# A change to a kernel

A Trainium2 kernel in Tile. Each change is traced through the code before it is run; then its result is given, and at the end why.

## The inputs

From the reference program:

~~~python
D_MODEL = 1024
BATCH = 1
SEQ = 512
DEPTH = 1
HG_WIDTH = D_MODEL // 2
HG_HEAD_DIM = 128
HG_HEADS = HG_WIDTH // HG_HEAD_DIM
ML_WIDTH = D_MODEL - HG_WIDTH
ML_V_DIM = 128
ML_HEADS = ML_WIDTH // ML_V_DIM
ML_QK_DIM = ML_V_DIM // 2
D_MIX = HG_WIDTH + ML_WIDTH
CONV_WIDTH = 4
D_FF = 2816
CHUNK = 64
EPS = 1e-6
SPLIT_SIZES = (HG_WIDTH, HG_WIDTH, HG_WIDTH, HG_WIDTH,
               ML_HEADS * ML_QK_DIM, ML_HEADS * ML_QK_DIM,
               ML_WIDTH, ML_WIDTH,
               ML_HEADS, ML_HEADS)
D_IN = 4 * HG_WIDTH + 2 * ML_HEADS * ML_QK_DIM + 2 * ML_WIDTH + 2 * ML_HEADS
kernel_name = "hymba_hgrn2_mlstm_macaron_sandwich"
_drawn_inputs = setup_inputs
def setup_inputs(seed: int = 0) -> dict:
    key = jax.random.key(seed)
    ks = jax.random.split(key, 16)
    nrm = jax.random.normal
    gate_bias = jnp.concatenate([
        0.1 * nrm(ks[8], (DEPTH, ML_HEADS)),
        jnp.linspace(3.0, 6.0, ML_HEADS)[None, :] + 0.1 * nrm(ks[9], (DEPTH, ML_HEADS))], axis=-1)
    return {
        "x": nrm(ks[0], (BATCH, SEQ, D_MODEL), jnp.float32),
        "norm_pre": 1.0 + 0.05 * nrm(ks[1], (DEPTH, 3, D_MODEL)),
        "norm_post": 1.0 + 0.05 * nrm(ks[2], (DEPTH, 3, D_MODEL)),
        "ffn1_w_in": nrm(ks[3], (DEPTH, D_MODEL, 2 * D_FF)) * D_MODEL ** -0.5,
        "ffn1_w_out": nrm(ks[4], (DEPTH, D_FF, D_MODEL)) * D_FF ** -0.5,
        "w_mix_in": nrm(ks[5], (DEPTH, D_MODEL, D_IN)) * D_MODEL ** -0.5,
        "conv_w": nrm(ks[6], (DEPTH, CONV_WIDTH, 2 * ML_HEADS * ML_QK_DIM)) * CONV_WIDTH ** -0.5,
        "conv_b": 0.02 * nrm(ks[7], (DEPTH, 2 * ML_HEADS * ML_QK_DIM)),
        "mlstm_gate_bias": gate_bias,
        "hgrn_lb_logits": 0.5 * nrm(ks[10], (DEPTH + 1, HG_WIDTH)),
        "hgrn_norm": 1.0 + 0.05 * nrm(ks[11], (DEPTH, HG_WIDTH)),
        "mlstm_norm": 1.0 + 0.05 * nrm(ks[12], (DEPTH, ML_WIDTH)),
        "w_mix_out": nrm(ks[13], (DEPTH, D_MIX, D_MODEL)) * D_MIX ** -0.5,
        "ffn2_w_in": nrm(ks[14], (DEPTH, D_MODEL, 2 * D_FF)) * D_MODEL ** -0.5,
        "ffn2_w_out": nrm(ks[15], (DEPTH, D_FF, D_MODEL)) * D_FF ** -0.5,
    }
def setup_inputs(seed=0):
    import zlib
    import numpy as np
    out = dict(_drawn_inputs(seed))
    spreads = {}
    factors = {'conv_b': 4.876}
    for name, (base, spread) in spreads.items():
        noise = np.random.default_rng([zlib.crc32(name.encode()), seed]).standard_normal(out[name].shape)
        drawn = base * np.exp(spread * noise) if base else spread * noise
        out[name] = __import__('jax').numpy.asarray(drawn.astype(out[name].dtype))
    for name, factor in factors.items():
        out[name] = (out[name] * factor).astype(out[name].dtype)
    return out
~~~

## The kernel

This version passes the check below. Parts that the changes do not touch are left out, as marked.

~~~python
from collections import deque
from contextlib import ExitStack, contextmanager
import concourse.bass as bass
import concourse.tile as tile
from concourse import mybir
from concourse.masks import make_identity
F32 = mybir.dt.float32
F32R = mybir.dt.float32r
AF = mybir.ActivationFunctionType
ALU = mybir.AluOpType
PSUM = bass.MemoryType.PSUM
P = 128
T = 512
D = 1024
FF = 2816
NT = T // P
ND = D // P
NF = FF // P
EPS = 1e-6
RAW, WBUF, PAD, LATE, FAR = 3, 4, 128, 112, 64
PAIRS = NF // 2
EARLY = 2
HALF = T // 2
KH = ND // 2
FILL = (15, 12, 2, 2)
NH = 4
W = 512
HQ, HF, HI, HG, MQ, MV, MO, MG = 0, 512, 1024, 1536, 2048, 2560, 3072, 3584
LEVELS = (1, 64, 32, 16, 8, 4, 2)
TINY = 1e-37
OUT = {
    "f1": ("p0 p1 k3 p5 p6 k4 p7 p8 p10 b2 p9", "r9 b2 p0 k3 p1 k4 p10 p5 p6 p7 p8", 4),
    "f2": ("p0 p1 k3 p5 p6 k4 p7 p8 p10 b2 p9", "r9 b2 p0 k3 p1 k4 p10 p5 p6 p7 p8", 4),
}
I32 = mybir.dt.int32
HEAD = 3
HEADS = [("c1", 0), ("c3", 0), ("c2", 0), ("c4", 0), ("p1", 1), ("e1", 0), ("e3", 0)]
HEADS += [("e2", 0), ("p1", 2), ("p2", 1), ("e4", 0), ("p2", 2)]
ORDER = HEADS + [(p, 1) for p in ("p7", "p5", "p3", "p6")] + [("p5", 2), ("p7", 2), ("p3", 2), ("p4", 1), ("p6", 2)]
for _t in range(HEAD, PAIRS):
    if _t == HEAD:
        ORDER += [("p1", _t), ("p3", _t), ("p5", _t), ("p4", _t - 1)] + [(p, _t) for p in ("p7", "p6", "p2")]
    else:
        ORDER += [("p1", _t), ("p4", _t - 1)] + [(p, _t) for p in ("p3", "p5", "p7", "p6", "p2")]
class Load:
    def __init__(self, key, src, a, b, ring="raw", depth=3, ahead=3, group=None):
        self.key, self.src, self.a, self.b, self.ring, self.depth, self.ahead = key, src, a, b, ring, depth, ahead
        self.group = group
class Item:
    def __init__(self, key, loads, rows=None, adds=(), dst=None, then=None, late=None, defer=False, apart=False):
        self.apart = apart
# ... lines 52 to 54 left out
class Layer:
    def __init__(self, ctx, tc, aps):
# ... lines 57 to 63 left out
        self.wt, self.free, self.slot = None, deque(range(WBUF)), {}
        self.ident = self.cp.tile([P, P], F32, name="ident")
        make_identity(nc, self.ident)
        self.nhalf = self.cp.tile([P, 8], F32, name="nhalf")
        nc.gpsimd.memset(self.nhalf, -0.5)
        self.xs = self.cp.tile([P, NT, D], F32, name="xs")
        x = self.xt = self.cp.tile([P, 8 * D + PAD], F32R, name="xq")
        self.at = (0, 2 * D + PAD, 4 * D + PAD, 6 * D + PAD)
        self.xq = [x[:, o : o + 2 * D].rearrange("p (b k t) -> p b k t", b=2, k=KH) for o in self.at]
        self.x0 = tuple(x[:, o : o + D].rearrange("p (k t) -> p k t", k=KH) for o in (0, D + 16))
        self.prm = self.cp.tile([P, 36], F32, name="prm")
    def name(self, s):
        self.uid += 1
        return f"{s}_{self.uid}"
    def ps(self):
        return self.psp.tile([P, 512], F32, tag="ps", bufs=8, name=self.name("ps"))
    def col(self, n=1):
        return self.sp.tile([P, n], F32, tag=f"col{n}", bufs={1: 12}.get(n, 4), name=self.name("col"))
    def gain(self, tag, row):
        g = self.cp.tile([P, D], F32, tag=tag, bufs=1, name=self.name(tag))
        self.nc.sync.dma_start(g, row.broadcast_to([P, D]))
        return g
    def gain_pe(self, tag, row):
        nc = self.nc
        g = self.cp.tile([P, D], F32, tag=tag, bufs=1, name=self.name(tag))
        r = self.hf[0:1, 14:16, :].rearrange("p a t -> p (a t)")
        nc.sync.dma_start(r, row)
        one = self.st("one", P)[:1]
        nc.gpsimd.memset(one, 1.0)
        self.spare = self.ps()
        self.spin(2)
        for h in range(2):
            ps = self.ps()
            v = slice(512 * h, 512 * h + 512)
            nc.tensor.matmul(ps, one, r[:, v], start=True, stop=True)
            nc.vector.tensor_copy(g[:, v], ps)
        return g
    def spin(self, n):
        for _ in range(n):
            self.nc.tensor.matmul(self.spare[:, :P], self.ident, self.ident, start=True, stop=True)
    def mm3(self, ps, sh, sl, mh, ml, start, stop, **kw):
        mm = self.nc.tensor.matmul
        mm(ps, sh, mh, start=start, stop=False, **kw)
        mm(ps, sh, ml, start=False, stop=False, **kw)
        mm(ps, sl, mh, start=False, stop=stop, **kw)
    def xop(self, k, part, t0, t1):
        if t1 - t0 == T:
            one, two = self.at[k // KH], self.at[2 + k // KH]
            whole = self.xt[:, one:]
            step = list(whole.ap)[0]
            return bass.AP(whole.tensor, whole.offset + part * D + k % KH * HALF, [list(step), [two - one, 2], [1, HALF]])
        q = self.xq[2 * (t0 // HALF) + k // KH]
        return q[:, part, k % KH, t0 % HALF : (t1 - 1) % HALF + 1]
    def weights(self, items):
# ... lines 118 to 120 left out
        for n, it in enumerate(self.items):
# ... lines 122 to 129 left out
        for ld in order:
            ring = rings.setdefault(ld.ring, [])
            before = ring[-ld.depth] if len(ring) >= ld.depth else None
            at = -1 if before is None else users[before.key][-1]
            ats[ld] = max(at, users[ld.key][0] - ld.ahead, ats[ring[-1]] if ring else -1)
            ring.append(ld)
            if ld.group is not None:
                latest[ld.group] = max(latest.get(ld.group, -1), at)
        for ld in order:
            self.due.setdefault(ats[ld] if ld.group is None else latest[ld.group], []).append(ld)
# ... lines 140 to 158 left out
    def split(self):
        nc = self.nc
        it = self.items.popleft()
        raw = self.raw[it.key]
        _, a, b = raw.shape
        if it.dst:
            w = it.dst()
        else:
            if self.wt is None:
                self.wt = self.wp.tile([P, (2 * D + 128) * WBUF], F32R, name="w")
            n = self.free.popleft()
            o = PAD + (2 * D + 128) * n - 16 * (it.late if it.late is not None else b == 512)
            w = self.wt[:, o : o + 2 * D].rearrange("p (b k t) -> p b k t", b=2, k=a)
            if it.apart:
                w = tuple(self.wt[:, v : v + D].rearrange("p (k t) -> p k t", k=a) for v in (o, o + D + 16))
            self.slot[id(w)] = n, w
        hi, lo = self.both(w)
        self.ready.append((w, it.dst is not None))
        rows = it.rows
        if rows is None:
            yield from self.cast(hi, lo, raw, it.defer)
        else:
            for j in range(a):
                nc.scalar.activation(hi[:, j], raw[:, j], AF.Copy, scale=rows[:, j : j + 1])
            yield
            for j in range(a):
                nc.vector.scalar_tensor_tensor(
                    lo[:, j], raw[:, j], rows[:, j : j + 1], hi[:, j].bitcast(F32), op0=ALU.mult, op1=ALU.subtract
                )
        with self.behind(*self.hold):
            for out, other in it.adds:
                o, c = self.raw[out], self.raw[other]
                nc.gpsimd.tensor_tensor(o, o, c, op=ALU.add)
        if it.then:
            it.then(raw)
        self.load_due(self.done)
        self.done += 1
        yield
    def cast(self, hi, lo, src, defer=False):
        nc = self.nc
        late, self.pend = self.pend, ()
        steps = [
# ... lines 201 to 214 left out
    def both(self, w):
        return w if isinstance(w, tuple) else (w[:, 0], w[:, 1])
# ... lines 217 to 233 left out
    def rpow(self, ss, a, b):
        nc = self.nc
        n = ss.shape[1]
        m, r = self.col(n), self.col(n)
        nc.gpsimd.tensor_scalar(m, ss, a, b, op0=ALU.mult, op1=ALU.add)
        nc.gpsimd.tensor_tensor(r, m, self.nhalf[:, :n], op=ALU.pow)
# ... lines 240 to 246 left out
    def two(self, dst, i, src):
        v = slice((i % 2) * P, (i % 2 + 1) * P)
# ... lines 249 to 253 left out
    def part(self, i, h, src):
        pv = self.turn(src, h)
        v = slice(i * P, (i + 1) * P)
        hi, lo = (q[:, :, v] for q in self.left["p2" if h else "p1"])
# ... lines 258 to 264 left out
    def sums(self, i, src):
        nc = self.nc
        v = slice((i % 2) * P, (i % 2 + 1) * P)
# ... lines 268 to 271 left out
        p1, p0 = self.turn(src, 1), self.turn(src, 0)
        a22 = self.hf[:, 10 + i, :].rearrange("p (c t) -> p c t", c=KH)
        s1, s2, s3, s4 = self.left["e1"], self.sq[2], self.sq[1], self.sq[0]
        a21, two = self.left["e1"], self.left["e2"]
        hi(a21, p0)
        hi(two, p1)
        nc.scalar.copy(a22, p1)
        lo(a21, p0)
        self.lowed = lo(two, p1)
        yield
        sub(p1, p0, a22)
        sub(p0, f[0], p0)
        hi(s3, p0)
        lo(s3, p0)
        yield
        sub(p0, f[0], p1)
        hi(s1, p1)
        lo(s1, p1)
        yield
        hi(s2, p0)
        sub(p1, f[1], p0)
        lo(s2, p0)
        yield
        hi(s4, p1)
        lo(s4, p1)
        yield
    def to_s(self, i, src):
        if i < 2:
            for h in range(2):
                g = self.part(i, h, src)
                for _ in range(3):
                    next(g)
                self.copies.append(g)
        else:
            self.gs.append(self.sums(i, src))
            next(self.gs[-1])
    def junk(self):
        return self.sp.tile([P, 512], F32, tag="junk", bufs=1, name=self.name("junk"))
    def rms(self, halves, scale=1.0):
        nc = self.nc
        s2 = 1.0 / (scale * scale)
        b = s2 * EPS
        for h in range(2):
            ss, m = self.col(), self.col()
            self.square = nc.scalar.activation(self.junk(), halves[h], AF.Square, accum_out=ss)
            nc.gpsimd.tensor_scalar(m, ss, s2 / D, b, op0=ALU.mult, op1=ALU.add)
            b = m
            yield m
        r = self.col()
        self.pow = nc.gpsimd.tensor_tensor(r, b, self.nhalf[:, :1], op=ALU.pow)
        yield r
    def pre(self, i, g):
        nc = self.nc
        x = self.xs[:, i, :]
        *_, r = self.rms([x[:, :512], x[:, 512:]])
        xn = self.xn_tile(i)
        for h in range(2):
            v = slice(512 * h, 512 * h + 512)
# ... lines 330 to 332 left out
    def post0(self, ps, g, scale):
        y = self.st("y")
        parts = [ps]
        rms = self.rms(parts, scale)
        self.mean = next(rms)
        self.nc.vector.tensor_tensor(y, ps, g[:, :512], op=ALU.mult)
        return y, parts, rms
    def post1(self, i, y, parts, rms, ps, g):
        nc = self.nc
        parts.append(ps)
        next(rms)
        nc.vector.tensor_tensor(ps, ps, g[:, 512:], op=ALU.mult)
        r = next(rms)
        for h, v in enumerate((y, ps)):
            x = self.xs[:, i, 512 * h : 512 * h + 512]
            added = nc.vector.scalar_tensor_tensor(x, v, r, x, op0=ALU.mult, op1=ALU.add)
        self.added = [self.square, added]
    @contextmanager
    def behind(self, *instructions):
        with ExitStack() as stack:
            for i in instructions:
                stack.enter_context(self.tc.issue_after(i.ins))
            yield
    def last(self, mm, ys, acc, g, after, trans, head):
        for i in range(NT):
            for left in mm(i):
                if i == NT - 1 and left == 2:
                    trans(i - 2)
            self.post1(i, *ys[i], acc[i], g)
            after(i)
            if i == 2:
                trans(0)
        head(trans)
    def in_mm(self, ps, w, t0, t1):
        hs = [(t, t + HALF) for t in range(t0, t1, HALF)]
        for k in range(ND):
            self.in_k(ps, w, k, hs)
    def in_k(self, ps, w, k, hs):
        mm = self.nc.tensor.matmul
        for n, (a, b) in enumerate(((0, 0), (0, 1), (1, 0))):
            for m, (u0, u1) in enumerate(hs):
                mm(
                    self.cols(ps, u0, u1), self.both(w)[a][:, k, :], self.xop(k, b, u0, u1),
                    start=k + n + m == 0, stop=k == ND - 1 and n == 2, skip_group_check=True,
# ... lines 377 to 379 left out
    def head_mm(self, w):
        ps = self.ps()
        for m, (a, b) in enumerate(((0, 0), (1, 0), (0, 1))):
            for k in range(ND):
                self.nc.tensor.matmul(
                    ps[:, :HALF], self.both(w)[a][:, k, :], self.xop(k, b, 0, HALF), start=m + k == 0, stop=m == 2 and k == ND - 1
                )
        self.head.append((w, ps))
    def border(self, one, steps, ys, acc, g, gain):
        nc = self.nc
        go = lambda f: next(f, None)
        self.head, xn, pts = [], {}, {}
        posts = [self.post_steps(i, *ys[i], acc[i], g) for i in range(NT)]
        pres = []
        gp = gain()
        def deal(i):
            for j, m in steps[i]:
                one(j, m)
# ... lines 398 to 400 left out
        def scaled(i):
            xn[i] = next(pres[i])
        def turned(i):
            pts[i] = [self.turn(xn[i], h) for h in range(2)]
        v = lambda i: slice((i % 2) * P, (i % 2 + 1) * P)
# ... lines 406 to 412 left out
        deal(0)
        for _ in range(3):
            go(posts[0])
        squares(0)
        deal(1)
        go(posts[1])
        go(posts[1])
        scaled(0)
        go(posts[1])
        squares(1)
        for m in range(4):
            one(2, m)
        turned(0)
        go(posts[2])
        go(posts[2])
        scaled(1)
        go(posts[2])
        high(0)
        for m in range(3):
            one(3, m)
# ... lines 433 to 436 left out
        one(3, 3)
        low(1)
        go(posts[3])
        scaled(2)
        go(posts[3])
        go(posts[3])
        self.head_mm(self.pull(False))
        turned(2)
        w2, w3 = self.split(), self.split()
# ... lines 446 to 449 left out
        for w in (w2, w3):
            for _ in w:
# ... lines 452 to 461 left out
    def post_steps(self, i, y, parts, rms, ps, g):
        parts.append(ps)
        next(rms)
        r = next(rms)
        yield
        self.nc.vector.tensor_tensor(ps, ps, g[:, 512:], op=ALU.mult)
        yield
        for h, v in enumerate((y, ps)):
            x = self.xs[:, i, 512 * h : 512 * h + 512]
            self.nc.vector.scalar_tensor_tensor(x, v, r, x, op0=ALU.mult, op1=ALU.add)
        yield
    def pre_steps(self, i, g):
        x = self.xs[:, i, :]
        *_, r = self.rms([x[:, :512], x[:, 512:]])
        yield
        xn = self.xn_tile(i)
        for h in range(2):
            v = slice(512 * h, 512 * h + 512)
            self.nc.vector.scalar_tensor_tensor(xn[:, v], x[:, v], r, g[:, v], op0=ALU.mult, op1=ALU.mult)
        yield xn
    def xn_tile(self, i):
        if i % 2:
            return self.hf[:, 16:18, :].rearrange("p a t -> p (a t)")
        return self.sp.tile([P, D], F32, tag="xn", bufs=1, name=self.name("xn"))
    def open_ffn(self, ctx):
        hp = self.hpool = ctx.enter_context(self.tc.tile_pool(name=self.name("hp"), bufs=1))
        self.hf = hp.tile([P, NF, T], F32, name=self.name("hf"))
        self.xf = [self.hf[:, j : j + 2, :].rearrange("p a (b t) -> p (a b) t", t=HALF) for j in (NF - 4, NF - 2)]
        sq = [hp.tile([P, 2 * D + PAD], F32R, tag="s", bufs=3, name=self.name("sq")) for _ in range(3)]
        hp.tile([P, 64], F32, name=self.name("pad"))
        self.sq = [self.place(t, KH, True) for t in sq]
        self.sq = [self.both(x) for x in self.sq]
        xq = [self.x0] + [self.both(x) for x in self.xq[1:]]
        part = lambda t, o: t[:, o : o + D].rearrange("p (k t) -> p k t", k=KH)
        self.stay = [(part(t, FAR), part(t, D + FAR)) for t in sq]
        self.left = {"p1": xq[0], "p2": xq[1], "p4": xq[3], "p5": xq[2], "p6": self.sq[2], "p7": self.sq[1], "p3": self.sq[0]}
        self.left.update({"c1": xq[0], "c2": xq[1], "c3": xq[0], "c4": xq[1]})
        self.left.update({"e1": xq[2], "e2": xq[3], "e3": xq[2], "e4": xq[3]})
        self.gs, self.held, self.copies = [], {}, []
        self.hs, self.bank, self.later, self.u, self.q, self.had = deque(), {}, deque(), {}, {}, set()
    def prod(self, p, t, feed=True):
        w, left = self.held.pop("c" + p[1]) if p[0] == "e" else self.pull(feed), self.left[p]
# ... lines 504 to 506 left out
        ps = self.bank[into, t] = self.bank.get((into, t)) or self.ps()
# ... lines 508 to 520 left out
    def half(self, t, n):
        return self.hf[:, 2 * t : 2 * t + 2, HALF * n : HALF * (n + 1)]
    def two_by(self, ps):
        return ps.rearrange("p (a t) -> p a t", a=2)
    def after(self, p, t):
# ... lines 526 to 530 left out
        elif p in ("c4", "e4"):
# ... lines 532 to 542 left out
        elif p == "p5":
            u = self.u[t] = self.st("u")
            tt(self.two_by(u), self.two_by(bank["p5", t]), h1, ALU.subtract)
        elif p == "p6":
            u = self.u.pop(t)
            q = self.q[t] = self.st("q")
            tt(q, bank["p6", t], u, ALU.add)
            tt(h1, self.two_by(q), self.two_by(bank["p7", t]), ALU.subtract)
        if p in ("p6", "p3") and {("p6", t), ("p3", t)} <= had:
            tt(bank["p3", t], self.q.pop(t), bank["p3", t], ALU.add)
        if p in ("p6", "p3", "p2") and {("p6", t), ("p3", t), ("p2", t)} <= had:
# ... lines 554 to 557 left out
    def holes(self):
        for _ in range(4):
            self.ps()
    def ffn_head(self, trans):
        norm, seen = self.normed, self.col()
# ... lines 563 to 565 left out
        with self.behind(*self.added):
            for _ in range(2):
                self.full_split()
        with self.behind(*norm):
            for g in self.copies:
                next(g)
            for _ in range(2):
                self.full_split()
        S = lambda: [next(g) for g in self.gs]
        then = {("e1", 0): S, ("e3", 0): S, ("e2", 0): S, ("e4", 0): S}
        for n, (p, t) in enumerate(HEADS):
# ... lines 577 to 581 left out
            self.after(p, t)
            if n == 0:
                with self.behind(*norm):
                    trans(2)
            elif n == 2:
                trans(3)
            elif (p, t) in then:
# ... lines 589 to 591 left out
    def start(self, norm, xn):
        norm(0)
        norm(1)
        q = [[self.part(i, h, xn[i]) for h in range(2)] for i in range(2)]
        step = lambda *gs: [next(g) for g in gs]
# ... lines 597 to 599 left out
        split = self.split()
        step(q[1][0], q[1][1])
        next(split)
        step(q[1][0])
        next(split)
        step(q[0][0], q[1][0])
        head = deque(HEADS)
        def prod():
            p, t = head.popleft()
            self.prod(p, t, False)
            return lambda: self.after(p, t)
# ... lines 611 to 656 left out
    def full_split(self):
        for _ in self.split():
            pass
    def ffn_in(self):
        for p, t in ORDER[len(HEADS) :]:
            self.feed()
            self.lag()
            self.prod(p, t)
            self.after(p, t)
            if t == PAIRS - 1 and p in ("p7", "p6"):
                self.hs.append(self.h_tile(len(self.hs)))
        self.feed()
        self.lag()
    def h_place(self):
        return self.place(self.hpool.tile([P, 2 * D + PAD], F32R, tag="s", bufs=3, name=self.name("hs")), 2, True)
    def h_tile(self, k2, dst=None, defer=False):
        t = self.h_place() if dst is None else dst
        for _ in self.cast(t[:, 0], t[:, 1], self.hf[:, 2 * k2 : 2 * k2 + 2, :], defer):
            pass
        return t
    def ffn_out(self, gpost_row, scale, after, trans, head):
        name = "f1" if head else "f2"
        LAST = OUT[name][2]
        seq = [(h, k2, kind) for h in range(2) for _, k2, kind in self.outs(name, h)]
        hs = self.hs
        for _ in range(len(hs)):
            hs.append((hs.popleft(), None))
        made = [len(hs)]
        flat = lambda q: q.rearrange("p b k t -> p b (k t)").rearrange("p b (k t) -> p b k t", k=2)
        kept, homes = {}, deque(flat(q) for q in self.xq)
        def more(n):
            while made[0] < min(n, len(seq)):
                h, k2, kind = seq[made[0]]
                if kind == "k" and k2 not in kept:
                    kept[k2] = self.h_tile(k2, homes.popleft()), self.s_tile(k2, homes.popleft())
                elif kind == "s" or kind == "b" and k2 not in kept:
                    kept[k2] = self.h_tile(k2), self.s_tile(k2)
                elif kind == "p":
                    kept[k2] = self.h_tile(k2, flat(self.xq[3]) if made[0] == len(seq) - 1 else None), None
                hs.append(kept[k2])
                made[0] += 1
        def out_mm(ps, w, h, i, first=False, stop=False):
            for kk in range(2):
                s = slice(i * P, (i + 1) * P)
                self.mm3(ps, h[:, 0, kk, s], h[:, 1, kk, s], w[:, 0, kk, :], w[:, 1, kk, :], first and kk == 0, stop and kk == 1, skip_group_check=True)
        def seven(acc, sums, begun, w, wt, h, hs_, stop):
            tok = lambda q, t: slice(HALF * q + P * t, HALF * q + P * (t + 1))
            col = lambda q: slice(HALF * q, HALF * (q + 1))
            w, wt = self.both(w), self.both(wt)
            first = ((1, h, 0, 0, w, 0, 0), (2, h, 1, 0, w, 1, 0), (3, hs_, 1, 0, w, 1, 1))
            then = ((5, hs_, 1, 1, wt, 0, 0), (6, hs_, 0, 0, wt, 1, 1), (7, hs_, 0, 1, wt, 0, 1), (4, h, 1, 1, wt, 1, 0))
            steps = [(f, 0, 1, t) for f in first for t in range(2)]
            steps += [(f, x, 0, t) for f in first for t in range(2) for x in range(2)]
            steps += [(f, x, y, t) for f in then for t in range(2) for x, y in ((0, 0), (0, 1), (1, 0))]
            last = {(f[0], t): n for n, (f, _, _, t) in enumerate(steps)}
            for n, ((p, a, ka, qa, b, kb, qb), x, y, t) in enumerate(steps):
                out = sums[p][:, col(t)] if p in sums else acc[2 * (p == 4) + t][:, col(p == 3)]
                self.nc.tensor.matmul(
                    out, a[:, x, ka, tok(qa, t)], b[y][:, kb, col(qb)],
                    start=p in sums and p not in begun, stop=stop and last[p, t] == n, skip_group_check=True,
                )
                begun.add(p)
        def gather(sums, pairs):
            x, y = (self.hf[:, 2 * k : 2 * k + 2, :].rearrange("p t (c v) -> p t c v", c=2) for k in pairs)
            u = self.sp.tile([P, D], F32, tag="xn", bufs=1, name=self.name("u2"))[:, :512]
            two = lambda t: t.rearrange("p (t v) -> p t v", t=2)
            self.flush()
            self.nc.scalar.copy(x[:, :, 0], two(sums[1]))
            add(two(u), two(sums[6]), x[:, :, 0])
            add(x[:, :, 1], two(sums[5]), two(u))
            add(y[:, :, 0], two(sums[7]), two(u))
            add(y[:, :, 1], two(sums[5]), y[:, :, 0])
            return [t[:, i].rearrange("p c v -> p (c v)") for t in (x, y) for i in range(2)]
        add = lambda out, a, b: self.nc.vector.tensor_tensor(out, a, b, op=ALU.add)
        g = self.gain("gpost", gpost_row)
        ys = []
        n = 0
        with self.tc.manual_schedule():
            for half in range(2):
                sums = {p: self.ps() for p in (1, 5, 6, 7)} if half else None
                acc = [self.ps() for _ in range(NT)]
                sums = sums or {p: self.ps() for p in (1, 5, 6, 7)}
                todo = self.outs(name, half)[: -LAST if half else None]
                begun, terms = set(), None
                fast = [k2 for _, k2, kind in todo if kind in "kbs"]
                for m, k2, kind in todo:
                    more(n + 2)
                    w = self.pull()
                    wt = self.pull() if kind in "kbs" else None
                    more(n + 3)
                    h, hs_ = hs.popleft()
                    if kind in "pr":
                        for i in range(NT):
                            out_mm(acc[i], w, h, i, m == 0, m == PAIRS - 1 or (half == 1 and i >= (2 if head else 3) and m == todo[-1][0]))
                    else:
# ... lines 752 to 758 stand in the diff
                        self.prod("p4", PAIRS - 1)
                    elif n == 2:
                        self.after("p4", PAIRS - 1)
                    self.lag()
                if half == 0:
                    self.flush()
# ... lines 765 to 772 stand in the diff
            ws = []
            for k2 in range(PAIRS - LAST, PAIRS):
                ws.append((k2, self.pull()))
# ... lines 776 to 784 stand in the diff
            out_mm(acc[j], w, hs[m][0], j, False, m == LAST - 1)
            if m == LAST - 1 and j < (2 if head else 3):
                add(acc[j], acc[j], terms[j])
            if j == NT - 1:
                self.drop(w)
        if head:
# ... lines 791 to 842 stand in the diff
            store(i, o, n)
    def fill(self, n):
        for _ in range(n):
            while self.jobs:
                try:
                    next(self.jobs[0])
                    break
                except StopIteration:
                    self.jobs.popleft()
    def until(self, name):
        while name not in self.got:
            self.fill(1)
    def job_f(self, name, then):
        w, ps = self.pull(), self.ps()
        for k in range(ND):
            self.in_k(ps, w, k, [(0, T)])
            if k < ND - 1:
# ... lines 860 to 862 left out
        self.got.add(name)
        yield
    def t_mm(self, ps, w, k, kk, i):
        s = (i * P, (i + 1) * P)
        self.mm3(ps, self.xop(k, 0, *s), self.xop(k, 1, *s), w[:, 0, kk, :], w[:, 1, kk, :], k == 0, k == ND - 1)
    def job_t(self, name, then):
        acc = [self.ps() for _ in range(NT)]
        for k2 in range(ND // 2):
            w = self.pull()
            for i in range(NT):
                for kk in range(2):
                    self.t_mm(acc[i], w, 2 * k2 + kk, kk, i)
                    if kk == 0:
# ... lines 876 to 878 left out
                if k2 == ND // 2 - 1:
                    then(i, acc[i])
                    if i == NT - 1:
                        self.got.add(name)
                yield
    def mix_items(self):
        w, wo = self.w_mix_in[0], self.w_mix_out[0]
        made = []
        def early():
            return tuple(self.hpool.tile([P, ND, P], F32R, tag="raw2", bufs=5, name=self.name("early")) for _ in range(2))
# ... lines 889 to 895 left out
        pair = lambda m, k2, c0: m[k2 * 2 * P : (k2 + 1) * 2 * P, c0 : c0 + 512].rearrange("(k p) d -> p k d", p=P)
        def t(c0):
            for k2 in range(4):
                item(pair(w, k2, c0), 2, 512)
        f(HF), f(HQ), f(MQ), t(HI), t(MV), t(HG), t(MO)
        for h in range(2):
            for k2 in range(4):
                item(pair(wo, k2, h * 512), 2, 512, self.prm[:, 28 + 2 * k2 : 30 + 2 * k2])
        return made
    def ffn_items(self, name, w_in, w_out):
        made = []
        place = {"p1": "a", "p2": "c", "p3": "d", "p4": "a", "p5": "a", "p6": "a", "p7": "b"}
        place.update({"c1": "a", "c2": "c", "c3": "b", "c4": "d"})
        adds = {}
        for t in range(1, PAIRS):
            if t >= HEAD:
                v1, v3 = ("p1", t), ("p4", t - 1)
            elif t > 1:
                v1, v3 = ("p3", t - 1), ("p6", t - 1)
            else:
                v1, v3 = ("p1", 1), ("p1", 2)
            for at, o, i in ((("p5", t), "a", "d"), (("p6", t), "a", "c"), (v1, "a", "b"), (v3, "b", "d")):
                adds.setdefault(at, []).append(((name, t, o), (name, t, i)))
        def load(t, r, group=None):
            ring = ("raw", 3) if t % 2 == 0 and r != "c" else ("raw2", 5)
            k, c = int(r in "cd"), int(r in "bd")
            c0 = c * FF + t * 2 * P
            src = w_in[k * 4 * P : (k + 1) * 4 * P, c0 : c0 + 2 * P].rearrange("(k p) f -> p k f", p=P)
            return Load((name, t, r), src, KH, 2 * P, *ring, 8, group)
        own = {("p1", t): [load(t, r) for r in "abdc"] for t in range(2, PAIRS)}
        own["c1", 0] = [load(t, r, None if (t, r) == (0, "d") else name) for t in range(2) for r in "acbd"]
        stay = {"c1": 1, "c3": 2, "c4": 0}
        for p, t in ORDER:
            if p[0] == "e":
                continue
            dst = (lambda n=stay[p]: self.stay[n]) if p in stay else None
            made.append(Item((name, t, place[p]), own.get((p, t), ()), None, adds.get((p, t), ()), dst))
        for h in range(2):
            for n, k2, kind in self.outs(name, h):
                src = w_out[k2 * 2 * P : (k2 + 1) * 2 * P, h * 512 : (h + 1) * 512].rearrange("(k p) d -> p k d", p=P)
                key = (name, "out", h, k2)
                made.append(Item(key, [Load(key, src, 2, 512, "raw2", 5, 8)], then=self.w_sums if kind in "kbs" else None, late=1 + (kind in "kbs"), apart=kind in "kbs"))
                if kind in "kbs":
                    made.append(Item(key, (), late=2, defer=True))
                if h == n == 0:
                    made.append(Item((name, PAIRS - 1, "a"), ()))
        return made
    def outs(self, name, h):
        return [(n, int(e[1:]), e[0]) for n, e in enumerate(OUT[name][h].split())]
    def w_sums(self, raw):
        sub = lambda out, a, b: self.nc.vector.tensor_tensor(out, a, b, op=ALU.subtract)
        (b11, b12), (b21, b22) = ((raw[:, k, :HALF], raw[:, k, HALF:]) for k in range(2))
        sub(b11, b12, b11)
        sub(b12, b22, b12)
        sub(b22, b22, b11)
        sub(b21, b21, b22)
    def s_tile(self, k2, dst=None):
        tt = lambda out, a, b, op: self.nc.vector.tensor_tensor(out, a, b, op=op)
        (a11, a21), (a12, a22) = ((self.hf[:, 2 * k2 + k, :HALF], self.hf[:, 2 * k2 + k, HALF:]) for k in range(2))
        tt(a22, a22, a21, ALU.add)
        tt(a21, a11, a21, ALU.subtract)
        tt(a11, a22, a11, ALU.subtract)
        tt(a12, a12, a11, ALU.subtract)
        return self.h_tile(k2, dst, True)
    def small_params(self):
        nc = self.nc
        mc = self.cp
        rows = self.sp.tile([36, P], F32, tag="junk", bufs=1, name="rows")
# ... lines 964 to 972 left out
        mx, e0, e1 = self.col(4), self.col(4), self.col(4)
# ... lines 974 to 978 left out
        nc.vector.tensor_tensor(e1, e0, e1, op=ALU.add)
# ... lines 980 to 983 left out
        nc.vector.tensor_scalar(self.oml, self.lb, -1.0, 1.0, op0=ALU.mult, op1=ALU.add)
# ... lines 985 to 991 left out
        self.one = mc.tile([P, 1], F32, name="one")
        nc.gpsimd.memset(self.one, 1.0)
    def masks(self, mc, mb):
# ... lines 995 to 997 left out
        self.D = mb.tile([P, 16, 32], F32, name="D")
        nc.gpsimd.memset(self.D, 0.0)
# ... lines 1000 to 1005 left out
        for n, c in enumerate(LEVELS):
# ... lines 1007 to 1015 left out
        for b in range(4):
            r = slice(32 * b, 32 * b + 32)
            nc.gpsimd.tensor_copy(self.mask[r], wide[r, :, 16 * b : 16 * b + 16])
            nc.gpsimd.tensor_copy(self.eye[r], square[r, r])
    def forget_gates(self, mb):
        nc = self.nc
        self.kk, self.G = [], []
        fs = []
        for p in range(2):
            f = (self.sp, mb)[p].tile([P, 2, T], F32, tag=("xn", "tmp")[p], bufs=1, name=self.name("f"))
            for a in range(2):
                w, ps = self.head[2 * p + a]
# ... lines 1028 to 1031 left out
        self.head = []
        self.fill(4)
        for p, f in enumerate(fs):
            for a in range(2):
                h = 2 * p + a
                nc.vector.tensor_scalar(
                    f[:, a], f[:, a], self.oml[:, h : h + 1], self.lb[:, h : h + 1], op0=ALU.mult, op1=ALU.add
                )
            kk = mb.tile([P, 2, T], F32, tag="kk", bufs=2, name=self.name("kk"))
            nc.vector.tensor_scalar(kk, f, -1.0, 1.0, op0=ALU.mult, op1=ALU.add)
            nc.scalar.activation(f, f, AF.Ln)
            self.kk.append(kk)
            self.fill(4)
        for p, f in enumerate(fs):
            G = mb.tile([P, 2, T], F32, tag="G", bufs=2, name=self.name("G"))
            for a in range(2):
                for c in range(NT):
                    s = slice(c * P, (c + 1) * P)
                    nc.vector.tensor_tensor_scan(G[:, a, s], self.one.broadcast_to([P, P]), f[:, a, s], 0.0, op0=ALU.mult, op1=ALU.add)
# ... lines 1051 to 1054 left out
    def hgrn_decays(self, p):
        nc = self.nc
        G, H = self.G[p], self.kk[p]
# ... lines 1058 to 1060 left out
        end = chunks(G)[:, :, P - 1 : P]
        eg = self.eend[:, 8 * p : 8 * p + 8]
        nc.scalar.activation(eg.rearrange("p (n o) -> p n o", o=1), end, AF.Exp)
# ... lines 1064 to 1068 left out
        nc.vector.tensor_tensor(chunks(d), end.broadcast_to([P, 8, P]), chunks(H), op=ALU.subtract)
# ... lines 1070 to 1080 left out
    def hgrn_lowest(self, p):
        nc = self.nc
        q, kk = self.q[p], self.kk[p]
        flat = lambda t: t.rearrange("p a t -> p (a t)")
        by2 = lambda t: flat(t).rearrange("p (b two) -> p b two", two=2)
        one = self.sp.tile([P, 2, T], F32, tag="xn", bufs=1, name=self.name("one"))
        near = self.st("near")
        nc.vector.tensor_tensor(one, q, kk, op=ALU.mult)
# ... lines 1089 to 1120 left out
    def hgrn_level(self, p, n, ke):
        nc = self.nc
        c = LEVELS[n]
        q, kk, G = self.q[p], self.kk[p], self.G[p]
# ... lines 1125 to 1153 left out
    def hgrn_levels(self, p, kes, per, then=lambda: None):
        L = [self.hgrn_lowest(p)] + [self.hgrn_level(p, n, kes[n % 2]) for n in range(1, len(LEVELS))]
# ... lines 1156 to 1161 left out
        both = lambda n: [next(L[m]) for m in (n, n + 1)]
# ... lines 1163 to 1188 left out
        for c, ps in zip(chunks, banks):
# ... lines 1190 to 1209 left out
        ps = self.ps()[:100]
# ... lines 1211 to 1226 left out
        t = self.sp.tile([P, T], F32, tag="junk", bufs=1, name="rowt")
# ... lines 1228 to 1248 left out
        nc.scalar.activation(b, b, AF.Exp, scale=-1.0)
# ... lines 1250 to 1267 left out
        nc.scalar.activation(y, ps, AF.Identity, scale=tap(3), bias=self.prm[:, 16 + n : 17 + n])
# ... lines 1269 to 1358 left out
    def hgrn_values(self, c):
# ... lines 1360 to 1366 left out
        sq = self.sp.tile([P, 512], F32, tag="junk", bufs=1, name=self.name("sq"))
        nc.scalar.activation(sq, ph, AF.Square)
        yield
        ss = self.col(4)
# ... lines 1371 to 1378 left out
    def mlstm_values(self, c):
# ... lines 1380 to 1397 left out
        of = lambda t, a: t.rearrange("p (q a v) -> p a q v", q=2, a=2)[:, a]
        sq = self.sp.tile([P, 512], F32, tag="junk", bufs=1, name=self.name("sq"))
        den, ab, ss, r = self.col(4), self.col(4), self.col(4), self.col(4)
# ... lines 1401 to 1409 left out
        nc.vector.tensor_tensor(ss, ss, r, op=ALU.mult)
        nc.vector.tensor_tensor(ss, ss, r, op=ALU.mult)
# ... lines 1412 to 1422 left out
    def chunks(self, make, n):
        G = [make(c) for c in range(NT)]
        for s in range(NT + 2):
            for back in (2, 1, 0):
                if 0 <= s - back < NT:
                    next(G[s - back])
            self.fill(n)
    def mixer(self):
        nc, tc = self.nc, self.tc
        self.got, self.jobs = set(), deque()
        with tc.tile_pool(name="ma", bufs=1) as ma:
# ... lines 1434 to 1441 left out
            with tc.tile_pool(name="mb", bufs=1) as mb:
# ... lines 1443 to 1455 left out
                with tc.issue_after(self.pow.ins):
                    self.gate_weights(ma, mb)
                self.forget_gates(mb)
                for ke in kes:
                    nc.scalar.copy(ke, self.kk[0])
                with tc.issue_after(self.pow.ins):
# ... lines 1462 to 1471 left out
            with tc.tile_pool(name="mc", bufs=1) as mc:
                self.y = mc.tile([P, NT, D], F32, name="y")
# ... lines 1474 to 1482 left out
                for pair in ((0, 1), (2, 3)):
                    G = [self.hgrn_values(c) for c in pair]
                    for _ in range(2):
                        for g in G:
                            next(g)
                        self.fill(2)
                    self.fill(2)
                    for g in G:
                        next(g)
# ... lines 1492 to 1501 left out
    def mix_out0(self):
        self.g = self.gain("gpost", self.norm_post[0][1:2, :])
        acc = [self.ps() for _ in range(NT)]
        self.ys = []
        for part in range(2):
            ws = [self.pull() for _ in range(2)]
            for i in range(NT):
                if part:
                    self.to_t(i, self.y[:, i], (1,))
                for n, w in enumerate(ws):
                    for kk in range(2):
                        self.t_mm(acc[i], w, 2 * (2 * part + n) + kk, kk, i)
                if part:
                    self.ys.append(self.post0(acc[i], self.g, 1.0))
            for w in ws:
                self.drop(w)
    def mix_out1(self, *then):
        acc = [self.ps() for _ in range(NT)]
        ws = [self.pull() for _ in range(4)]
        def mm4(i):
            for k2, w in enumerate(ws):
                for kk in range(2):
                    self.t_mm(acc[i], w, 2 * k2 + kk, kk, i)
                if i == NT - 1:
                    self.drop(w)
                yield 3 - k2
        self.last(mm4, self.ys, acc, self.g, *then)
def layer(tc, aps):
    with ExitStack() as ctx:
        L = Layer(ctx, tc, aps)
        nc = tc.nc
        x, out = aps["x"], aps["out"]
        pre, post = aps["norm_pre"][0], aps["norm_post"][0]
        L.weights(
            L.ffn_items("f1", aps["ffn1_w_in"][0], aps["ffn1_w_out"][0]) + L.mix_items()
            + L.ffn_items("f2", aps["ffn2_w_in"][0], aps["ffn2_w_out"][0])
        )
        gp, xn = [None], [None] * NT
        def norm(i, row=None):
            if i == 0 and row is not None:
                gp[0] = L.gain("gpre", pre[row : row + 1, :])
            xn[i] = L.pre(i, gp[0])
        def trans(i):
            L.to_t(i, xn[i])
        def trans_s(i):
            L.to_s(i, xn[i])
        def store(i, o=0, n=D):
            for h in range(o, o + n, 512):
                v = slice(h, h + min(n, 512))
                nc.sync.dma_start(out[0, i * P : (i + 1) * P, v], L.xs[:, i, v])
        with ExitStack() as f1:
            L.open_ffn(f1)
            with tc.manual_schedule():
                first = L.start_loads()
                gp[0] = L.gain_pe("gpre", pre[0:1, :])
                for i in range(NT):
                    for h in range(2):
                        v = slice(512 * h, 512 * h + 512)
                        (nc.scalar if i < 2 and h else nc.sync).dma_start(L.xs[:, i, v], x[0, i * P : (i + 1) * P, v])
                    if i:
                        L.load(first.popleft())
                    if i == 1:
                        nc.scalar.activation(L.col(), L.nhalf[:, :1], AF.Exp)
                while first:
                    L.load(first.popleft())
                L.start(norm, xn)
            L.small_params()
            L.ffn_in()
            L.ffn_out(post[0:1, :], 0.5, lambda: L.gain("gpre", pre[1:2, :]), None, True)
        L.mixer()
        with ExitStack() as f2:
            L.open_ffn(f2)
            L.mix_out1(lambda i: norm(i, 2), trans_s, L.ffn_head)
            L.ffn_in()
            L.ffn_out(post[2:3, :], 0.5, store, lambda i: None, None)
# ... lines 1577 to 1581 left out
def kernel(**inputs):
# ... lines 1583 to 1589 left out
    for name in _INS:
        a = _np.ascontiguousarray(inputs[name])
        arrays[f"in_{name}_dram"] = a
        args.append(nc.dram_tensor(f"in_{name}_dram", a.shape, _mybir.dt.from_np(a.dtype), kind="ExternalInput").ap())
    for i, (shape, dtype) in enumerate(_OUTS):
        dt = _mybir.dt.from_np(_np.dtype(dtype))
        args.append(nc.dram_tensor(f"out_{i}_dram", shape, dt, kind="ExternalOutput").ap())
# ... lines 1597 to 1600 left out
~~~

## The check

Each version is built for the chip and then run in the instruction-level simulator with its race detector on. The run must end, and the outputs must be finite and agree with the reference within bounds. A version can fail by a data race, a semaphore race, a deadlock, NaN or inf, wrong values, a read of memory that it has not written, or a refusal by the build. The simulator fills memory that was never written with NaN and refuses most reads of bytes that still belong to an earlier tile. Tile gives a tile its slot at its first write; tiles of one tag take their slots in the order in which the code first writes them, while other ready work may be reordered; a deadlock over slots is found when the kernel is built.

## Change 1, to the kernel above

~~~diff
--- before.py
+++ after.py
@@ -752,7 +752,7 @@
                         seven(acc, sums, begun, w, wt, h, hs_, k2 == fast[-1])
                         self.drop(wt)
                     self.drop(w)
-                    if fast and k2 == fast[-1]:
+                    if fast and k2 == fast[-1] and not (half and m == todo[-1][0]):
                         terms = gather(sums, [k for _, k, kind in self.outs(name, 0) if kind == "k"])
                     n += 1
                     if n == 1:
@@ -765,8 +765,8 @@
                     for i in range(NT):
                         add(acc[i], acc[i], terms[i])
                     ys = [self.post0(acc[i], g, scale) for i in range(NT)]
-                else:
-                    for j, p in ((2, 1), (3, 5)) if head else ((3, 1),):
+                elif head:
+                    for j, p in ((2, 1), (3, 5)):
                         left, acc[j] = acc[j], sums[p]
                         self.nc.tensor.matmul(acc[j], h[:, 0, 0, :P], self.both(w)[0][:, 0, :], start=True, stop=False, skip_group_check=True)
                         add(acc[j], left, terms[j])
@@ -776,9 +776,15 @@
                 more(n + 1)
                 n += 1
             self.flush()
+            if terms is None:
+                terms = gather(sums, [k for _, k, kind in self.outs(name, 0) if kind == "k"])
             for _ in range(EARLY):
                 if self.items and self.items[0].dst:
                     self.full_split()
+        def opened():
+            left, acc[-1] = acc[-1], sums[1]
+            self.nc.tensor.matmul(acc[-1], self.both(h)[0][:, 0, :P], self.both(ws[0][1])[0][:, 0, :], start=True, stop=False, skip_group_check=True)
+            add(acc[-1], left, terms[-1])
         steps = {0: [(0, 0), (0, 1), (1, 0), (0, 2), (0, 3)], 1: [(1, 1), (1, 2), (1, 3)]}
         def one(j, m):
             w = ws[m][1]
@@ -791,52 +797,36 @@
             with self.tc.manual_schedule():
                 self.border(one, steps, ys, acc, g, after)
             return
-        def half(j, m, c):
-            h, w, v = hs[m][0], ws[m][1], slice(HALF * c, HALF * (c + 1))
-            s = slice(j * P, (j + 1) * P)
-            for kk in range(2):
-                for n, (x, y) in enumerate(((0, 0), (0, 1), (1, 0))):
-                    self.nc.tensor.matmul(
-                        acc[j][:, v], h[:, x, kk, s], w[:, y, kk, v], start=False, stop=kk == 1 and n == 2, skip_group_check=True
-                    )
         with self.tc.manual_schedule():
-            self.finish(one, half, LAST, ys, acc, g, scale, after)
-    def finish(self, one, half, last, ys, acc, g, scale, store):
+            self.finish(one, opened, LAST, ys, acc, g, scale, after)
+    def finish(self, one, opened, last, ys, acc, g, scale, store):
         posts = [self.post_steps(i, *ys[i], acc[i], g) for i in range(NT - 1)]
         def deal(i):
             for m in range(last):
                 one(i, m)
-        def rest(i, n=2):
-            for _ in range(n):
+        def rest(i):
+            for _ in range(2):
                 next(posts[i])
-            if n == 2:
-                store(i)
+            store(i)
         deal(0)
+        opened()
         next(posts[0])
+        rest(0)
         deal(1)
         next(posts[1])
-        rest(0)
         rest(1)
         deal(2)
         next(posts[2])
         rest(2)
-        for m in range(last - 1):
-            one(NT - 1, m)
-        self.end(half, last - 1, ys[-1], acc[-1], g, scale, store)
-    def end(self, half, m, part, ps, g, scale, store):
+        deal(NT - 1)
+        self.end(ys[-1][0], acc[-1], g, scale, store)
+    def end(self, y, ps, g, scale, store):
         nc, i = self.nc, NT - 1
-        y, _, rms = part
-        s2 = 1.0 / (scale * scale * D)
-        b, r = self.mean, self.col()
-        for c in range(2):
-            half(i, m, c)
-            v = slice(HALF * c, HALF * (c + 1))
-            ss, n = self.col(), self.col()
-            nc.scalar.activation(self.junk()[:, v], ps[:, v], AF.Square, accum_out=ss)
-            nc.vector.tensor_scalar(n, ss, s2, b, op0=ALU.mult, op1=ALU.add)
-            b = n
-            nc.vector.tensor_tensor(ps[:, v], ps[:, v], g[:, 512 + HALF * c : 512 + HALF * (c + 1)], op=ALU.mult)
-        nc.gpsimd.tensor_tensor(r, b, self.nhalf[:, :1], op=ALU.pow)
+        ss, m, r = self.col(), self.col(), self.col()
+        nc.scalar.activation(self.junk(), ps, AF.Square, accum_out=ss)
+        nc.vector.tensor_scalar(m, ss, 1.0 / (scale * scale * D), self.mean, op0=ALU.mult, op1=ALU.add)
+        nc.gpsimd.tensor_tensor(r, m, self.nhalf[:, :1], op=ALU.pow)
+        nc.vector.tensor_tensor(ps, ps, g[:, 512:], op=ALU.mult)
         x = self.xs[:, i, :]
         for o, n, t in ((0, 512, y), (512, HALF, ps[:, :HALF]), (512 + HALF, HALF, ps[:, HALF:])):
             nc.vector.scalar_tensor_tensor(x[:, o : o + n], t, r, x[:, o : o + n], op0=ALU.mult, op1=ALU.add)
~~~

### Trace

1. The diff, in order.
   - Hunk 1: skips the in-loop `gather` when the last fast pair is the last trip of half 1. It touches `terms` and `sums`.
   - Hunk 2: `else` becomes `elif head`, so f2 no longer moves `acc[3]` to `sums[1]` inside the loop.
   - Hunk 3: adds a fallback `gather`, and `opened()`, which makes that move later. It reads `h`, `ws[0][1]`, `terms[-1]` and the old `acc[3]`, and writes bank `sums[1]`.
   - Hunk 4: removes `half`. `finish` now takes `opened`, calls it after `deal(0)`, and runs all of `deal(3)`. `end` now squares a whole bank in one ACT instruction, using `col` and `junk` tiles.

2. Hunk 1, with numbers. For f2 half 1, `todo` is the string less its last 4 entries: r9 b2 p0 k3 p1 k4 p10, m = 0..6. `fast` is [2, 3, 4], so `fast[-1]` is 4, met at m = 5, while `todo[-1][0]` is 6. The added condition is true there, so `gather` runs in the loop as before. In half 0, `fast` is [3, 4, 2] and `fast[-1]` is met at m = 9 with `half` 0, so it runs there too. f1 has the same strings. `terms` is therefore never None at the fallback, and hunk 1 changes nothing for these strings.

3. Hunk 2, f1: `head` is True, so the pairs (2,1),(3,5) are unchanged, and `opened` is only defined, since the head branch returns before `finish`. In f2, `head` is None and the move now happens only in `opened`. The old `acc[3]` group still closes at m = 6 through `i >= (2 if head else 3)`, so it holds a finished sum until then.

4. Does the seeding in `opened` accumulate properly? The matmul with `start=True` into `sums[1]` sets the written bits, `add(acc[-1], left, terms[-1])` overwrites the data, and later matmuls have `first` False. The Trainium skill (PSUM) states that VectorE writes leave the bits alone and that a matmul without `first_mm` adds where the bit is set. The operands `both(h)[0][:,0,:P]` and `ws[0][1]` have contraction 128, 128 rows and 512 columns, one bank. `left` is the add's only PSUM input, because `terms` lives in `self.hf`. `gather` has read `sums[1]` already. The arithmetic is sound provided `h` can be read.

5. Who owns `h` when `opened` runs? The closure holds the last value of `h, hs_ = hs.popleft()`. `hs` starts with the tiles of pairs 0 and 1, which are seq entries 0 and 1, and each trip pops one. There are 11 + 7 = 18 trips, so the last pop is seq entry 17, p10. Nothing printed rebinds `h` afterwards: `more` has its own local `h`.

6. Which memory is p10 in? `elif kind == "p"` calls `self.h_tile(k2, flat(self.xq[3]) if made[0] == len(seq) - 1 else None)`. The seq length is 22, so only entry 21 (p8) goes to `xq[3]`. Entry 17 gets None and so uses `h_place`: `tag="s", bufs=3`. Entries 18 (p5), 19 (p6) and 20 (p7) also take new tag-"s" tiles.

7. The timing of those tiles, by hand. In the last loop trip n = 17: `more(n + 2)` is 19 and makes entry 18; `more(n + 3)` is 20 and makes entry 19. The live tiles are then p10, p5 and p6, exactly 3 slots. After the trip n = 18. The `ws` loop runs `more(19)` and `more(20)`, which make nothing, then `more(21)`, which makes entry 20 (p7), then `more(22)`, which makes entry 21 in `xq[3]`.
   The cast for p7 is thus the fourth tag-"s" tile, and its first write needs a slot.

8. Which slot can it take? p5 and p6 are read as `hs[0][0]` and `hs[1][0]` by `out_mm` in every `deal`, up to `deal(3)`. p10 was free earlier: its last reader was the in-loop matmul `h[:, 0, 0, :P]`, traced before the `ws` loop. In the new code its last reader is the matmul in `opened`, traced after `deal(0)`. A tile is released only after all of its accessors, so p10 is held until that matmul completes.

9. Could the matmul in `opened` run ahead of p7's cast? `finish` runs `deal(0)` before `opened()`. `deal(0)` calls `one(0, m)` for m = 0..3, and `one(0, 2)` reads `hs[2][0]`, which is p7's tile. Both are TensorE work inside `tc.manual_schedule()`. The skill's TensorE page states that matmuls start and complete in program order. So `opened` waits behind the matmul that reads p7, that matmul waits for p7's cast, the cast waits for p10's slot, and the slot waits for `opened`: a cycle.
   Even apart from the PE order, p7 is cast in code before `opened`, and four tiles p10, p5, p6, p7 must coexist at `opened` in 3 slots.

10. Could something else free a slot? r9 and b2 hold older "s" tiles in `kept`, but their last reads are at m = 0 and m = 1 of half 1, and they have to be gone already for p10, p5 and p6 to fit. The 3 `self.sq` tiles of `open_ffn` use the same tag and count, so there is no fourth slot. The body of `place` is left out, but it is handed the tile made in `h_place`, so its result is a view of that slot.

11. Is the cycle in f1 too? No: f1 keeps the in-loop seed and returns through `border`. Only the second `ffn_out` is struck.

12. Remaining places. `posts` covers indices 0..2, and `acc[-1]` is read for `end` after `opened` has rebound it. `one(3, m)` skips its `add` because 3 < 3 is false, so `terms[3]` is added once. In `end`, `m` chains on `self.mean`, the mean of token tile 3's first half. It is a `col` tile with 9 later ones from the three posts and 3 from `end`; it is read before the last of those, `r`, is written, so 12 slots suffice. `ACT` reading `ps` and VectorE writing it in place is a tracked dependency on one tile. `y` is `ys[-1][0]`, as before. These close.

13. Weighing: the arithmetic of the move and the new `end` stand. The late read of `h` in `opened` extends p10's life past the allocation of p7 in a three-slot tag, and the slot wait closes on itself on every schedule. The build is where such a slot cycle is found, ahead of any value. The forecast is a deadlock over the tag "s" slots in the second feed-forward block.

Verdict before the run: it deadlocks (chance of passing: 4 in 100).

### Result

The version deadlocked.

~~~text
DeadlockException: Deadlock detected!
Tile hs_807_9300 (needed by I-9301, InstTensorCopy from kernel.py::201) is waiting for a slot of tag 's' of pool 'hp_547' (bufs=3); all of that tag's slots are held by hs_803_9187, hs_804_9216, hs_806_9271.
If the tiles on a line above must be live at the same time, raise bufs= for their tag or give some of them another tag.
  line 1587, in kernel: with _tile.TileContext(nc) as tc:
~~~

## Trying a fix

Steps 7 to 9 found it: `hs_807_9300` is p7's tile, and `hs_803_9187`, `hs_804_9216`, `hs_806_9271` are p10, p5, p6 in 3 slots. The seed in `opened` needs a written operand that is alive anyway; `hs[0][0]` is, until `deal(NT - 1)`.

~~~diff
--- before.py
+++ after.py
@@ -784,5 +784,5 @@
         def opened():
             left, acc[-1] = acc[-1], sums[1]
-            self.nc.tensor.matmul(acc[-1], self.both(h)[0][:, 0, :P], self.both(ws[0][1])[0][:, 0, :], start=True, stop=False, skip_group_check=True)
+            self.nc.tensor.matmul(acc[-1], self.both(hs[0][0])[0][:, 0, :P], self.both(ws[0][1])[0][:, 0, :], start=True, stop=False, skip_group_check=True)
             add(acc[-1], left, terms[-1])
         steps = {0: [(0, 0), (0, 1), (1, 0), (0, 2), (0, 3)], 1: [(1, 1), (1, 2), (1, 3)]}
~~~

The last reader of p10 is again a matmul of the loop, so p7 takes its slot before `deal(0)`. The new operand has the same layout, and its product is overwritten by `add(acc[-1], left, terms[-1])`, so no value changes. The tag "ps" stays at 4 `acc` plus 4 `sums`, which is 8. A second fault, hidden until now in `end` or its 12 `col` slots, is the remaining risk, and it looks small. Chance of passing: 92 in 100.

The patched version passed the check.

The run confirms that reading p5's tile in `opened` ends the slot deadlock and that the outputs agree with the reference; the patched version was not run on a chip. The patch cures the fault: p10's last read moves ahead of p7's cast. It gives up no part of the change, and the late seed stays. The fallback `gather` is unreachable with these strings, so the run proves nothing about it.

## Why change 1 failed

The deciding rule is that a slot frees only after every accessor of its tile has finished. It comes from Tile's release model, and the message shows it at work. Before the change the seed matmul stood after the last trip of half 1, ahead of the `ws` loop, so p10 had no reader behind a matmul that needed p7. The patched seed reads a tile that `one` needs until `deal(NT - 1)` anyway.

On a chip. The build stops while the instructions are being ordered, so no program exists and nothing reaches a chip.

The trace in hindsight. The forecast was right. Steps 7 to 9 decided it: three live tiles, a fourth cast, and `opened` behind a matmul that reads the fourth.

Step 7 is false in one detail: "`more(n + 2)` is 19 and makes entry 18". Two entries exist at n = 0, so up to n = 17 each `more(n + 3)` makes one and `more(n + 2)` makes none. Entry 18 (p5) came from `more(19)` at n = 16, and n = 17 made only entry 19. The three live tiles and the fourth stand, so the finding is unaffected.

The last sentence of step 9 is false too: code order alone does not make four tiles coexist. In the first passing kernel `more(14)` at n = 11 casts p0 in the code before the last reads of p9's tile and b2's two, all tagged "s", and the cast merely waits for the matmuls of p9. In the failing version the order of the matmuls, with `one(0, 2)` ahead of `opened`, closes the cycle.

Step 10 inferred the left-out `place` from its argument; the message's bufs=3 and three holders settle that no fourth slot existed. The failing version never ran the arithmetic closed in steps 4 and 12. The patched version did, with another seed operand, and passed.

To carry over. When a read of a pooled tile is moved later, for example through a closure that keeps the loop's last value, list the tiles of that tag first written before the new read and compare the live ones with `bufs`. Then see whether the moved read is queued behind an instruction that needs the next slot.
